# A change to a kernel

A Trainium2 kernel in raw Bass. Each change is traced through the code before it is run; then its result is given, and at the end why.

## The inputs

From the reference program:

~~~python
D_MODEL = 1024
BATCH = 1
SEQ = 512
DEPTH = 2
GRID_W = 64
CTX_LEN = 256
N_MIXERS = 2
N_FNET_LAYERS = (DEPTH + 1) // 2
N_RWKV_LAYERS = DEPTH // 2
N_VRES_LAYERS = N_RWKV_LAYERS - 1
FNET_GROUPS = 4
FNET_GROUP_DIM = D_MODEL // FNET_GROUPS
HEAD_SIZE = 64
N_HEADS = D_MODEL // HEAD_SIZE
D_DECAY_LORA = 64
D_AAA_LORA = 64
D_MV_LORA = 32
D_GATE_LORA = 128
N_DIRS = 2
N_EXPERTS = 16
D_EXPERT = 1024
CAPACITY_FACTOR = 2
NORM_EPS = 1e-6
LNX_EPS = 64e-5
HEAD_DIM = 64
N_GROUP_HEADS = 4
GROUP_WIDTH = N_GROUP_HEADS * HEAD_DIM
MIX_WIDTH = 4 * GROUP_WIDTH
MLA_Q_RANK = 256
MLA_KV_RANK = 128
MLA_NOPE = 64
MLA_ROPE = 32
MLA_V = 64
SWA_KV_HEADS = 2
SWA_WINDOW = 128
IDX_HEADS = 8
IDX_DIM = 32
DSA_TOPK = 256
FOX_HEADS = 4
D_FF = 4 * D_MODEL
ROPE_THETA = 10000.0
Q_BLOCK = 128
EPS = 1e-6
IN_WIDTH = sum(IN_SPLITS)
_drawn_inputs = setup_inputs
def setup_inputs(seed=0):
    out = dict(first_inputs(seed))
    for name, value in second_inputs(seed + 1).items():
        if name != "x":
            out[name + "_2"] = value
    return out
def setup_inputs(seed=0):
    import zlib
    import numpy as np
    out = dict(_drawn_inputs(seed))
    spreads = {}
    factors = {'ada_b': 3.033,
     'fnet_bo': 7.535,
     'rw_w1': 3.38,
     'rw_w2': 3.361,
     'rw_lnx_b': 8.0,
     'mla_q_norm_2': 8.0,
     'mla_kv_norm_2': 5.794,
     'swa_sinks_2': 8.0,
     'fox_b_f_2': 3.88}
    for name, (base, spread) in spreads.items():
        noise = np.random.default_rng([zlib.crc32(name.encode()), seed]).standard_normal(out[name].shape)
        drawn = base * np.exp(spread * noise) if base else spread * noise
        out[name] = __import__('jax').numpy.asarray(drawn.astype(out[name].dtype))
    for name, factor in factors.items():
        out[name] = (out[name] * factor).astype(out[name].dtype)
    return out
~~~

## The kernel

This version passes the check below. Parts that the changes do not touch are left out, as marked.

~~~python
import concourse.bass as bass
from concourse import mybir
from contextlib import ExitStack, contextmanager
import itertools
import math
import numpy as np
D = 1024
KT = D // 128
NX, NC = 512, 256
NE = 16
CAPX, CAPC = 2 * NX // NE, 2 * NC // NE
FILL = CAPX + CAPC
# ... lines 13 to 20 left out
HEADS = 4
# ... lines 22 to 27 left out
for _name, _w in [("c", 16), ("ada_b", 96), ("norm_g", 32), ("fnet_bo", 8), ("final_g", 8), ("mix", 48),
                  ("rwp", 81), ("router", 256), ("layer2", 54), ("final2", 8)]:
    VEC[_name] = (_n, _n + _w)
# ... lines 31 to 34 left out
for _name, _w in [("ident", 128), ("ones", 128), ("headones", 128), ("iota_row", CAPX), ("rows", 6),
                  ("chunk", 780), ("level", 12 * CH), ("strict", 2 * CH), ("incl", 2 * CH),
                   ("eye2", CH)]:
    TAB1[_name] = (_n, _n + _w)
# ... lines 39 to 42 left out
for _name, _w in [("cos64", 512), ("sin64", 512), ("cos32", 512), ("sin32", 512), ("rot64", 128), ("rot32", 128),
                  ("causal", 512), ("hide", 256), ("hidden", 512), ("upto", 512)]:
    TAB2[_name] = (_n, _n + _w)
# ... lines 46 to 49 left out
for _name, _w in [("C", 2 * 129), ("S", 2 * 128), ("cx", 2 * 257), ("cc", 129), ("sx", 2 * 255), ("sc", 127), ("alt", 386), ("w128", 1024)]:
    FN[_name] = (_n, _n + _w)
# ... lines 52 to 62 left out
for _d in range(2):
    _a = 1 - _d
    _zs = iter([("z", _a, _j) for _j in range(1, NCH)])
# ... lines 66 to 68 left out
    RK_PE += [("L", _d, _l, _g) for _l in range(LOOPED) for _g in range(2)]
# ... lines 70 to 75 left out
    _zs = iter([("z", _a, _j) for _j in range(1, NCH - 1)])
# ... lines 77 to 85 left out
    LV_DVE += [("T", _d, 0, _b) for _b in range(3)] + [("T", _d, _l, _g) for _l in range(1, LEVELS + 1) for _g in range(2)]
    LV_ACT += [("mv", _d, 2)] + [("HT", _d, _l, _g) for _l in range(1, LEVELS) for _g in range(2)]
    LV_POOL += [("ni", _d, _b) for _b in range(3)]
# ... lines 89 to 92 left out
for _name in RK_PE:
    _k, _rest = _name[0], _name[1:]
    if _k == "pre":
        RK_READ[_name] = {(1, 0)[_rest[1]]: [("act", (("pw", "pwc")[_rest[1]], _rest[0]))],
                          (5, 2)[_rest[1]]: [("act", (("pa", "pac")[_rest[1]], _rest[0]))]}
    elif _k == "z":
        RK_READ[_name] = {6: [("dve", _name)]} if _rest[1] < 11 else {}
        if _rest[1] == GC:
            RK_READ[_name][7] = [("dve", ("yf", _rest[0]))]
    elif _k == "kv":
        RK_READ[_name] = {(3, 0, 3)[_rest[1]]: [("dve", ("bc",) + _rest)]}
        if _rest[1]:
            RK_READ[_name][(None, 2, 4)[_rest[1]]] = [("dve", ("y",) + _rest)]
    elif _k in ("bc", "y"):
        RK_READ[_name] = {}
    elif _k == "sb":
        RK_READ[_name] = {_b: [("act", ("nt",) + _rest), ("act", ("ba",) + _rest)] for _b in (4, 5)}
    elif _k == "sk":
        RK_READ[_name] = {_b: [("dve", ("kt",) + _rest)] for _b in (0, 1)}
    elif _k == "L":
        _d, _l, _g = _rest
        RK_READ[_name] = {4 * _g + _b: [("lvd", ("T", _d, _l + 1, _g))] if _b < 2 else [("lva", ("HT", _d, _l + 1, _g))] for _b in range(4)}
    elif _k == "HT":
        RK_READ[_name] = {(2, 0)[_rest[2]] + _b: [("lvd", ("T", _rest[0], LEVELS, _rest[2]))] for _b in range(2)}
    else:
        _by = {"mean": ("dve", ("cen",)), "gate": ("dve", ("res",)), "x0": ("lvd", ("T", _rest[0], 0, _rest[-1]) if _k == "x0" else ())}
        _by.update({"mv": ("lva", _name)} if _rest[-1:] == (2,) else {})
        _by.update({_q: ("dve", _name) for _q in ("ar", "bonus")})
        RK_READ[_name] = {RK_BANK[_k][_rest[-1] if _rest else 0]: [_by.get(_k, ("act", _name))]}
RK_FREE, _last = {}, {}
for _before in (1, 0):
    for _name in RK_PE:
        RK_FREE[_name] = {_b: [(_e, _s, _was - _before) for _e, _s in _steps] for _b in RK_READ[_name] if _b in _last
                          for _was, _steps in [_last[_b]]}
        for _b, _steps in RK_READ[_name].items():
            _last[_b] = (_before, _steps)
def rk_count(order, p, name):
    return p * len(order) + (len(order) + place_in(order, name))
def lv_count(order, p, name):
    return p * len(order) + place_in(order, name) + LV_FIRST * (order is LV_ACT)
VARIANTS = ("mla", "swa", "fox", "dsa")
ATTENTION = [(_v, _i) for _v in VARIANTS for _i in range(NX // 128)]
AT_PE, AT_DVE, AT_ACT = [], [], []
def _index(i, half):
    return [("ix", i, h) for h in range(4 * half, 4 * half + 4)]
AT_PE += [("vtb", 0), ("vtb", 1), ("x", "cqi0"), ("x", "cqi1"), ("rot", "cqi0"), ("x", "cki"), ("rot", "cqi1"), ("x", "acq0"),
          ("rot", "cki"), ("x", "acq1")] + _index(1, 0) + [("x", "ackv")] + _index(1, 1) + [("x", "akr"), ("ss", 0), ("ss", 1)]
AT_PE += _index(2, 0) + [("x", "bk")] + _index(2, 1) + [("rot", "akr"), ("x", "bq0"), ("rot", "bk")] + _index(3, 0)
# ... lines 141 to 152 stand in the diff
AT_DVE += [("r", "qr0"), ("r", "qr1"), ("r", "bq1"), ("keep", 1), ("keep", 2), ("u", "cq0"), ("u", "cq1"), ("r", "cq0")]
# ... lines 154 to 161 stand in the diff
    AT_DVE += [("red", _u + 1, 2), ("red", _u + 1, 3)] * _more + [("ev", _u)]
TURNED = ["cqi0", "cqi1", "cki", "akr", "bk", "bq0", "qr0", "qr1", "bq1", "cq0", "cq1", "ck0", "ck1"]
AT_BANK, AT_FREE = {}, {}
# ... lines 165 to 171 stand in the diff
    if _name in (("uq", 2), ("uq", 3)):
        _by = ("dve", "u", TURNED[4 + _name[1]])
    if _k == "ss":
        _by = ("act", "root")
    AT_BANK[_name] = _b
    AT_FREE[_name] = [_read[_b]] if _b in _read else []
    _read[_b] = _by
class Steps:
    def __init__(self, order):
        self.order, self.last = order, 0
    def next(self, *name):
        at = place_in(self.order, name)
        n, self.last = at - self.last, at
        assert n > 0, name
        return n
    def one(self, *name):
        n = self.next(*name)
        assert n == 1, name
        return n
    def rest(self):
        n, self.last = len(self.order) - self.last, 0
        return n
class Tally:
    def __init__(self):
        self.n = 0
        self.loops = []
    def at(self, more=0):
        v = self.n + more
        for i, per in self.loops:
            v = i * per + v
        return v
EX_PE = {
    True: ["xs0", "xs1", "xsc", "putx", "putc", "g0", "u0", "g1", "T0", "u1", "T1", "d0", "d1",
           "sx0", "sx1", "sx2", "sx3", "sc0", "sx4", "sx5", "sx6", "sx7", "sc1"],
    False: ["xs0", "xs1", "putx", "g0", "u0", "g1", "T0", "u1", "T1", "d0", "d1"] + [f"sx{_f}" for _f in range(8)],
# ... lines 207 to 235 left out
class Side:
# ... lines 237 to 239 left out
        self.bank, self.width = 0, 8
# ... lines 241 to 248 left out
        self.bank = 0
# ... lines 250 to 273 left out
    def loop(self, name, turns):
        first = {k: t.n for k, t in self.t.items()}
        with self.eng.Fori(0, turns) as i:
            for k, t in self.t.items():
                t.loops.append((i, PER.get(name, {}).get(k, 0)))
            yield i
            for k, t in self.t.items():
                t.loops.pop()
                got = t.n - first[k]
                if got and got != PER.get(name, {}).get(k, 0):
                    self.K.wrong.add((name, k, got))
                if got:
                    t.n = first[k] + PER.get(name, {}).get(k, 0) * turns
def build(nc, slabs_d, vecs_d, tabs1_d, tabs2_d, aux_d, lora_d, x_d, ctx_d, out_d, kv_d):
    f32 = mybir.dt.float32
    ALU = mybir.AluOpType
    ACT = mybir.ActivationFunctionType
    AX = mybir.AxisListType.X
    stack = ExitStack()
    with stack:
        def sb(name, shape):
            return stack.enter_context(nc.sbuf_tensor(name, shape, f32))
        def sem(name):
            return stack.enter_context(nc.semaphore(name))
        ring = [sb(f"ring{s}", [128, KT, HALF]) for s in range(RING)]
        resx, resc = sb("resx", [128, KT, NX]), sb("resc", [128, KT, NC])
        hx, hc = sb("hx", [128, KT, NX]), sb("hc", [128, KT, NC])
        vecs, tabs1 = sb("vecs_sb", [128, NVEC]), sb("tabs1_sb", [128, NTAB1])
        mod = sb("mod", [128, 2, 6, KT, 2])
        mods = mod[:, :, :, :, :].rearrange("p l j k c -> p (l j k) c")
        cell = sb("cell", [1, 1])[:, :]
        tiny = sb("tiny", [128, 1])[:, :]
        work = sb("work", [128, WORK])
        PB = stack.enter_context(nc.psum_tensor("bank", [128, 8, 512], f32))
        P = [PB[:, i, :] for i in range(8)]
        slab_loaded = [sem(f"slab_loaded{s}") for s in range(2 * RING)]
        at_pe, at_dve, at_act, pe_steps, dve_steps = (sem(n) for n in ("at_pe", "at_dve", "at_act", "pe_steps", "dve_steps"))
        rk_pe, rk_dve, rk_act, rk_pool = (sem(n) for n in ("rk_pe", "rk_dve", "rk_act", "rk_pool"))
        kv_staged, kv_stored, k_loaded, v_loaded, g_loaded = (sem(n) for n in ("kv_staged", "kv_stored", "k_loaded", "v_loaded", "g_loaded"))
        ex_filled, ex_drained, ex_drained_act = (sem(n) for n in ("ex_filled", "ex_drained", "ex_drained_act"))
        norm_dve, norm_act, norm_pe, norm_pool = (sem(n) for n in ("norm_dve", "norm_act", "norm_pe", "norm_pool"))
        final_squared, gain_squared, final_added, final_summed = (sem(n) for n in ("final_squared", "gain_squared", "final_added", "final_summed"))
        squares_added, early_added = sem("squares_added"), sem("early_added")
        late_summed, late_copied, late_turned, late_placed, late_ready = (sem(n) for n in ("late_summed", "late_copied", "late_turned", "late_placed", "late_ready"))
        mix_filled, mix_drained = sem("mix_filled"), sem("mix_drained")
        ff_pe, ff_act, ff_drained, ff_made, ff_pool, ff_turned = (sem(n) for n in ("ff_pe", "ff_act", "ff_drained", "ff_made", "ff_pool", "ff_turned"))
        tok_filled, tok_drained, rows_stored = (sem(n) for n in ("tok_filled", "tok_drained", "rows_stored"))
        scattered, rows_back, act_steps = (sem(n) for n in ("scattered", "rows_back", "act_steps"))
        index_summed, index_ready, gathered, pool_steps = (sem(n) for n in ("index_summed", "index_ready", "gathered", "pool_steps"))
        slab_used, filled, drained, fed, mix_used = (sem(n) for n in ("slab_used", "filled", "drained", "fed", "mix_used"))
        asked, answered, tables_loaded, aux_loaded, stored = (sem(n) for n in ("asked", "answered", "tables_loaded", "aux_loaded", "stored"))
        class K:
            wrong = set()
            banks = P
        def vec(name):
            return vecs[:, VEC[name][0]:VEC[name][1]]
        def tab(name):
            return tabs1[:, TAB1[name][0]:TAB1[name][1]]
        def cut(whole, at, *shape):
            n = math.prod(shape)
            v = whole[:, at:at + n]
            if len(shape) == 2:
                v = v.rearrange("p (a b) -> p a b", a=shape[0])
            if len(shape) == 3:
                v = v.rearrange("p (a b c) -> p a b c", a=shape[0], b=shape[1])
# ... lines 339 to 501 left out
        S, o = cut(work, o, HEADS, NX), o + HEADS * NX
        PT, o = cut(work, o, HEADS, NX), o + HEADS * NX
# ... lines 504 to 541 left out
        cumk = rcf.rearrange("p (h n) -> p h n", h=HEADS)
        o = 1536
        aux = hcf[:, 0:o]
        pv, o = cut(hcf, o, 27), o + 32
        lf, o = cut(hcf, o, 4, HEADS), o + 16
        le, o = cut(hcf, o, 4, HEADS), o + 16
        sink, o = cut(hcf, o, HEADS), o + HEADS
        small, t8 = cut(hcf, o, 2), cut(hcf, o + 8, 8)
        o += 16
        lows, sums, esink = ([cut(hcf, o + at + HEADS * j, HEADS) for j in range(2)] for at in (0, 8, 16))
        rstd2, final_inv, final_root = (PT[:, j, :] for j in range(3))
        OT = hx
        VARIANTS_OUT = ("mla", "swa", "dsa", "fox")
        def span(v, i):
            return (128 * max(0, i - 1) if v == "swa" else 0), 128 * (i + 1)
        TURN = {"cqi0": (Fm, 10, 32, None), "cqi1": (Fm, 11, 32, None), "cki": (Fm, 17, 32, None), "akr": (Fm, 16, 32, None),
                "bk": (Fm, 5, 64, None), "bq0": (Fm, 3, 64, -64 ** -0.5), "bq1": (Fm, 4, 64, -64 ** -0.5),
                "qr0": (QR, 0, 32, -96 ** -0.5), "qr1": (QR, 1, 32, -96 ** -0.5), "cq0": (Fm, 6, 64, -64 ** -0.5),
                "cq1": (Fm, 7, 64, -64 ** -0.5), "ck0": (Fm, 8, 64, None), "ck1": (Fm, 9, 64, None)}
        PLAIN = {"acq0": 0, "acq1": 1, "ackv": 2, "dq0": 12, "dq1": 13, "dk0": 14, "dk1": 15}
        def rows_of(h):
            return slice(64 * (h % 2), 64 * (h % 2) + 64)
        def factors(v, h):
            return {"mla": [(QN[:, h // 2, :], KN[:, h // 2, :]), (QR[:, h // 2, :], Fm[:, 16, :])],
                    "swa": [(Fm[:, 3 + h // 2, :], Fm[:, 5, :])], "dsa": [(Fm[:, 6 + h // 2, :], Fm[:, 8 + h // 2, :])],
                    "fox": [(Fm[:, 12 + h // 2, :], Fm[:, 14 + h // 2, :])]}[v]
        def values(v, h):
            return {"mla": (VA, 64 * h), "swa": (VT, 64 * (h % 2)), "dsa": (VT, 128 + 64 * h), "fox": (VT, 384 + 64 * h)}[v]
        def at_done(engine, l, *name):
            order, count = {"pe": (AT_PE, at_pe), "dve": (AT_DVE, at_dve), "act": (AT_ACT, at_act)}[engine]
            return count, l * len(order) + place_in(order, name)
        def at_bank(*name):
            return P[AT_BANK[name]]
        CHAIN = [tuple(range(NCH)), (3, 2, 1, 0) + tuple(range(NCH - 1, 3, -1))]
        BATCHES = [slice(GC * b, GC * b + GC) for b in range(3)]
        def ex_count(order, l, i, name, first=0):
            per = {c: len(order[c]) if isinstance(order, dict) else len(order) for c in (True, False)}
            names = order[l == 0] if isinstance(order, dict) else order
            return i * per[l == 0] + (first + (NE // 2 * per[True] if l else 0) + place_in(names, name))
        def ex_pe(l, i, name):
            return ex_count(EX_PE, l, i, name)
        def ex_dve(l, i, name):
            return ex_count(EX_DVE, l, i, name, len(EX_DVE[True]))
        def ex_act(l, i, name):
            return ex_count(EX_ACT, l, i, name)
        def ex_bank(l, name):
            return P[EX_BANK[l == 0][name][0]]
        MIX = {"w": 1, "a": 4, "g": 5, "k": 2, "v": 3, "r": 0}
        LORA = [(0, NC, NX, "w"), (1, 0, NC, "w"), (2, NC, NX, "a"), (3, 0, NC, "a"), (4, NC, NX, "g")]
        WIDE = [(what, half) for what in "kvr" for half in range(2)]
        def wide(what, half):
            if what == "r":
                return [(((2, 3, 0, 1), (6, 7, 2, 3))[half][m4], m4, NC, NX) for m4 in range(4)]
            return [(2 * m4 + q, m4, at, n) for m4 in range(4) for q, (at, n) in enumerate(((NC, NX), (0, NC)))]
        DECAY = -math.exp(-0.5)
        CHUNKED = "p (c n) -> p c n"
        def rk_done(engine, p, *name):
            order = {"pe": RK_PE, "dve": RK_DVE, "act": RK_ACT, "pool": RK_POOL}[engine]
            return {"pe": rk_pe, "dve": rk_dve, "act": rk_act, "pool": rk_pool}[engine], rk_count(order, p, name)
        def lv_done(engine, p, *name):
            order = {"lvd": LV_DVE, "lva": LV_ACT, "lvp": LV_POOL}[engine]
            return {"lvd": lv_dve, "lva": lv_act, "lvp": lv_pool}[engine], lv_count(order, p, name)
        def rk_bank(*name):
# ... lines 605 to 609 left out
        def score_banks(name):
            b = {"sb": 4, "sk": 0}[name]
            return PB[:, b:b + 2, :].rearrange("p x n -> p (x n)")
        def factor_copies(name, kind):
            b, at = {"sb": 4, "sk": 0}[name], {"key": 128, "a": 384}[kind]
            return PB[:, b:b + 2, at:at + 128].rearrange("p x (c n) -> p x c n", c=2)
        PAIRED = "p (q i) n -> p q i n"
        def level_banks(kind, g):
            b = {"H": (0, 4), "HT": (2, 6), "last": (2, 0)}[kind][g]
            return PB[:, b:b + 2, 0:3 * CH].rearrange("p x (i n) -> p x i n", i=3)
# ... lines 620 to 712 left out
        def _(pe):
# ... lines 714 to 877 left out
            def moe(l, ctx):
# ... lines 879 to 949 left out
                def experts(i, by_dma=False):
# ... lines 951 to 985 left out
                    def turned(h):
                        bx = bank(f"T{h}x")
                        for q in range(4):
                            m = pe.transpose(bx[:, q * 128:(q + 1) * 128], hidx[:, q * 128:(q + 1) * 128], ident)
                        if ctx:
                            bcx = bank(f"T{h}c")
# ... lines 992 to 1125 left out
            def banks(p, *name, after=()):
# ... lines 1127 to 1129 left out
                for engine in ("dve", "act", "pool"):
                    order = {"dve": RK_DVE, "act": RK_ACT, "pool": RK_POOL}[engine]
                    last = max(((-step[1], place_in(order, step[2:])) for step in list(after) + freed if step[0] == engine), default=None)
                    if last:
                        pe.wait_ge(*rk_done(engine, p + last[0], *order[last[1] - 1]))
                for engine, order in (("lvd", LV_DVE), ("lva", LV_ACT), ("lvp", LV_POOL)):
                    last = max(((-step[1], place_in(order, step[2:])) for step in list(after) + freed if step[0] == engine), default=None)
# ... lines 1137 to 1142 left out
            def turned_inverse(p, d, b):
                out, = banks(p, "x0", d, b, after=[("lvp", 0, "ni", d, b)])
                other, = banks(p, "mv", d, b, after=[("act", 1, "vt", 1), ("dve", 1 - d, "mt", d, b)])
# ... lines 1146 to 1166 left out
            def key_sums(p, h):
                at, n = ((0, NC), (NC, NX))[h]
                out, = banks(p, "kn", h, after=[("act", 0, "kq"), *[("act", 0, "pac", 0)] * (p < 0)])
# ... lines 1170 to 1172 left out
            def head_sums(p, name, x, engine, step):
                out, = banks(p, name, after=[(engine, 0) + step])
                mm(out[:, :], headones, x, 0, 1).then_inc(rk_pe, rk.next(name))
            def gate_product(p):
                pe.wait_ge(g_loaded, p * 16 + 16)
                out, = banks(p, "gate", after=[("act", 0, "var")])
# ... lines 1179 to 1183 left out
            def looped_levels(p, d):
                ts, hs = lv_count(LV_DVE, p, ("T", d, 0, 0)), lv_count(LV_ACT, p, ("HT", d, 1, 0))
                banks(p, "L", d, 0, 0)
# ... lines 1187 to 1193 left out
                for l in range(LOOPED):
                    for g in range(2):
                        rk.one("L", d, l, g)
            def last_level(p, d, g):
                banks(p, "HT", d, LOOPED, g, after=[("lvd", 0, "T", d, LOOPED, g), ("lva", 0, "HT", d, LOOPED, g)])
                level_products(level_banks("last", g), TL, NT[d], g).then_inc(rk_pe, rk.one("HT", d, LOOPED, g))
            def chain(p, d, j):
                c = CHAIN[d][j]
                out = banks(p, "z", d, j, after=[("dve", d, "zi", d) if j == 1 else ("dve", 0, "z", d, j - 1)]
# ... lines 1203 to 1208 left out
            def scores(p, d, b, between=None):
                banks(p, "sb", d, b, after=[("pool", 0, "dec", d, b), ("dve", 0, "ara", d)])
# ... lines 1211 to 1233 left out
            def inverse_times(p, d, b):
                out, = banks(p, "wu", d, b, after=[("lvd", 0, "T", d, LEVELS, int(b > 0)), ("lva" if b == 2 else "act", 0, "mv", d, b)])
# ... lines 1236 to 1243 left out
            def chunk_products(p, d, b, beside=None):
                out, = banks(p, "ar", d, b, after=[("act", 0, "wu", d, b)] + [("pool", 0, "qm", d, b)] * (b > 0))
# ... lines 1246 to 1364 left out
            kept_warm(P[0], 1)
            gate_product(KT)
            kept_warm(P[0], 1)
            pe.wait_ge(*rk_done("dve", KT, "res"))
            me.first_bank()
            me.width = 7
            dense_summed([(Rx[:, 1:KT + 1, :], NX)], [(sqx3, P[7], NX)], 2)
            me.width = 8
            moe(1, False)
            for n, k in enumerate((0, 2, 4, 6, 7)):
                if k < 6:
                    pe.wait_ge(final_added, n + 1)
                else:
                    pe.wait_ge(final_squared, k + 1)
                m = mm(P[0][:, :], ones, sq2[:, k, :], n, 5)
            m.then_inc(norm_pe, me.add("np"))
            for n, k in enumerate((0, 2, 4, 6)):
                pe.wait_ge(final_added, n + 4)
                m = mm(P[7][:, :], ones, sq_gain[:, k, :], n, 4)
            m.then_inc(final_summed, 1)
            kept_warm(P[1], 2)
            me.t["np"].n += 1
            me.t["na"].n += 2 * KT + 1
            me.t["nd"].n += 2 * KT
            def at_ready(l, *name, after=()):
                for engine, order in (("dve", AT_DVE), ("act", AT_ACT)):
                    last = max((place_in(order, step[1:]) for step in list(after) + AT_FREE.get(name, []) if step[0] == engine), default=0)
                    if last:
                        pe.wait_ge(*at_done(engine, l, *order[last - 1]))
                pe.sem_inc(pe_steps)
                return P[AT_BANK[name]] if name in AT_BANK else None
            def at_slab():
                pe.wait_ge(slab_loaded[me.slot()], me.landed())
                return me.next_slab()
            with me.loop("layer", 2) as l:
                ak = Steps(AT_PE)
                def product(name, w, c0):
                    out = at_ready(l, "x", name)
                    for k in range(KT):
                        m = mm(out[:, :], w[:, k, c0:c0 + 128], hx[:, k, :], k, KT)
                    m.then_inc(at_pe, ak.one("x", name))
                def by_token(out, w, c0, n, tt):
                    for k in range(KT):
                        m = mm(out, hx[:, k, tt * 128:(tt + 1) * 128], w[:, k, c0:c0 + n], k, KT)
                    return m
                def rotated(name):
                    out = at_ready(l, "rot", name, after=[("dve", "u", name)])
                    mm(out[:, :], tab2(f"rot{TURN[name][2]}"), sines[TURNED.index(name) % 3], 0, 1).then_inc(at_pe, ak.one("rot", name))
                def index_scores(i, half):
                    n = 128 * (i + 1)
                    for h in range(4 * half, 4 * half + 4):
                        out = at_ready(l, "ix", i, h, after=[("dve", "r", "cki")])
                        rows = slice(32 * (h % 4), 32 * (h % 4) + 32)
                        mm(out[:, 0:n], Fm[rows, 10 + h // 4, 128 * i:128 * i + 128], Fm[rows, 17, 0:n], 0, 1).then_inc(at_pe, ak.one("ix", i, h))
                def low_rank(j):
                    out = at_ready(l, "uq", j, after=[("dve", "nrm")])
                    if j < 4:
                        for k in range(2):
                            m = mm(out[:, :], uq[:, k, j * 128:(j + 1) * 128], Fm[:, k, :], k, 2)
                    else:
                        m = mm(out[:, :], ukv[:, (j - 4) * 128:(j - 3) * 128], Fm[:, 2, :], 0, 1)
                    m.then_inc(at_pe, ak.one("uq", j))
                def forgets(h):
                    out = at_ready(l, "fg", h, after=[("dve", "lf", 2)])
# ... lines 1429 to 1431 left out
                def logits(u, pair):
                    v, i = ATTENTION[u]
                    k0, k1 = span(v, i)
                    n = k1 - k0
                    outs = [at_ready(l, "L", u, h) for h in pair]
                    parts = len(factors(v, 0))
                    for part in range(parts):
                        for out, h in zip(outs, pair):
                            q, key = factors(v, h)[part]
                            m = pe.matmul(out[:, 0:n], q[rows_of(h), 128 * i:128 * i + 128], key[rows_of(h), k0:k1], start=(part == 0), stop=(part == parts - 1 and v != "fox"))
                            if part == parts - 1 and v != "fox":
                                m.then_inc(at_pe, ak.one("L", u, h))
                    if v == "fox":
                        for out, h in zip(outs, pair):
                            pe.matmul(out[:, n - 128:n], ident, tab2("hidden")[:, 384:512], start=False, stop=True).then_inc(at_pe, ak.one("L", u, h))
                def turned(u, h):
                    v, i = ATTENTION[u]
                    k0, k1 = span(v, i)
                    out = at_ready(l, "T", u, h, after=[("act", "exp", u, h)])
                    for a in range(0, k1 - k0, 128):
                        m = pe.transpose(out[:, a:a + 128], S[:, h, a:a + 128], ident)
                    m.then_inc(at_pe, ak.one("T", u, h))
                def times_values(u, pair):
                    v, i = ATTENTION[u]
                    k0, k1 = span(v, i)
                    nk = (k1 - k0) // 128
                    out = at_ready(l, "A", u, after=[("act" if h < 2 else "dve", "pt", u, h) for h in pair])
                    for kk in range(nk):
                        for h in pair:
                            vt, vc = values(v, h)
                            m = mm(head_place(out, h), vt[:, k0 // 128 + kk, vc:vc + 64], PT[:, h, kk * 128:(kk + 1) * 128], kk, nk)
                    return m
                def head_place(out, h):
                    return out[64 * (h % 2):64 * (h % 2) + 64, 128 * (h // 2):128 * (h // 2) + 128]
                def roots_spread(u):
                    out = at_ready(l, "R", u, after=[("dve", "rs", u)])
                    for h in range(HEADS):
                        m = mm(head_place(out, h), sums[u % 2][:, h:h + 1].to_broadcast([128, 64]), ident, 0, 1)
                    m.then_inc(at_pe, ak.one("R", u))
# ... lines 1471 to 1477 left out
                for j in range(2):
                    out = at_ready(l, "vtb", j)
# ... lines 1480 to 1497 left out
                product("akr", w, 0)
                for j, tiles in enumerate(((0, 1), (2,))):
                    out = at_ready(l, "ss", j, after=[("act", "x", "ackv")])
# ... lines 1501 to 1506 left out
                rotated("akr")
# ... lines 1508 to 1511 left out
                uq = aux[:, 0:1024].rearrange("p (k n) -> p k n", k=2)
# ... lines 1513 to 1515 left out
                for j in range(2):
                    out = at_ready(l, "va", j)
# ... lines 1518 to 1522 left out
                pe.drain().then_inc(slab_used, 1)
                index_scores(3, 1)
                rotated("qr0")
                w = at_slab()
                for tt in range(4):
                    out = at_ready(l, "vta", tt)
                    by_token(out[:, :], w, 0, 512, tt).then_inc(at_pe, ak.one("vta", tt))
                    if tt == 0:
                        rotated("qr1")
                        rotated("bq1")
                    elif tt == 1:
                        forgets(0)
                        forgets(1)
                    elif tt == 2:
                        forgets(2)
                        forgets(3)
                pe.drain().then_inc(slab_used, 1)
                w = at_slab()
                product("cq0", w, 0)
                product("cq1", w, 128)
                rotated("cq0")
                product("ck0", w, 256)
                rotated("cq1")
                product("ck1", w, 384)
                pe.drain().then_inc(slab_used, 1)
                rotated("ck0")
                w = at_slab()
# ... lines 1550 to 1573 stand in the diff
                me.first_bank()
                me.width = 7
                dense_summed([(OT, NX)], [(sq2, P[7], NX)], l * 2 + 3)
                me.width = 8
                me.t["na"].n += 1
                me.t["nd"].n += 2 * KT
                pe.wait_ge(drained, me.first_bank())
                def block_of(n, a, sums, b, ready=None, turned=None, made=None, last=True):
                    def term(name, left, right, each=None):
                        count = left.shape[1]
                        for k in range(count):
                            if each:
                                each(k)
                            m = mm(ff_result(n, name), left[:, k, :], right[:, k, :], k, count)
                            if name == "p3" and k == 0 and last:
                                m.then_inc(slab_used, 1)
                        return m
                    def summed(step):
                        pe.wait_ge(ff_pool, l * (4 * FF) + (4 * n + step))
                        if turned:
                            pe.wait_ge(ff_turned, l * 4 + step)
                    if n >= 2:
                        pe.wait_ge(ff_drained, l * FF + (n - 1))
                    term("p1", a["a11"], b["b11"], ready and ready(0))
                    term("p2", a["a12"], b["b21"], ready and ready(1))
                    summed(1)
                    if made is not None:
# ... lines 1601 to 1635 left out
        def _(act):
# ... lines 1637 to 1685 left out
            def moe(l, ctx):
# ... lines 1687 to 1708 left out
                def experts(i, by_dma=False):
# ... lines 1710 to 1715 left out
                    def turned(h):
                        act.wait_ge(ex_filled, ex_pe(l, i, f"T{h}"))
                        if ctx:
# ... lines 1719 to 1725 left out
                            act.activation(hidTc[:, 4 * h:4 * h + 4, :].rearrange("p (a c) n -> p c a n", a=2),
                                           ex_bank(l, f"T{h}c")[:, 0:256].rearrange("p (c a n) -> p c a n", c=2, a=2), ACT.Copy)
                        act.activation(hidTx[:, 4 * h:4 * h + 4, :], ex_bank(l, f"T{h}x")[:, :].rearrange("p (q n) -> p q n", q=4),
# ... lines 1729 to 1766 left out
            def copied(p, dst, src, *name, scale=1.0):
                act.wait_ge(*rk_done("pe", p, *({"nt": "sb", "ba": "sb"}.get(name[0], name[0]),) + name[1:]))
# ... lines 1769 to 1835 left out
            def level_copies(p, d, l):
                for g in range(2):
                    act.wait_ge(*rk_done("pe", p, "L", d, l - 1, g))
# ... lines 1839 to 1947 left out
            with me.loop("layer", 2) as l:
# ... lines 1949 to 1952 left out
                ak = Steps(AT_ACT)
# ... lines 1954 to 1971 left out
                def exponentials(u, pair):
                    v, i = ATTENTION[u]
                    n = span(v, i)[1] - span(v, i)[0]
                    for h in pair:
                        low = lows[u % 2][:, h:h + 1]
                        act.wait_ge(*at_done("dve", l, "red", u, h))
                        if v == "swa":
                            act.activation(esink[u % 2][:, h:h + 1], pv[:, 19 + h:20 + h], ACT.Exp, bias=low)
                        act.activation(S[:, h, 0:n], at_bank("L", u, h)[:, 0:n], ACT.Exp, bias=low, scale=-1.0, accum_out=sums[u % 2][:, h:h + 1])
                        act.drain().then_inc(at_act, ak.one("exp", u, h))
                def weights_back(u, h):
# ... lines 1983 to 1985 left out
                    act.wait_ge(*at_done("pe", l, "T", u, h))
                    act.activation(copied_to, at_bank("T", u, h)[:, 0:n], ACT.Copy).then_inc(at_act, ak.one("pt", u, h))
                def roots_back(u):
                    act.wait_ge(*at_done("pe", l, "R", u))
                    if u > 0:
                        act.wait_ge(*at_done("dve", l, "ev", u - 1))
                    act.activation(spread, at_bank("R", u)[:, 0:256], ACT.Copy).then_inc(at_act, ak.one("rb", u))
# ... lines 1993 to 1998 left out
                act.activation(le, le, ACT.Ln).then_inc(at_act, ak.one("lfl"))
                squared("acq1")
                relu_of(1, 0)
                squared("ackv")
                relu_of(1, 1)
                act.wait_ge(*at_done("pe", l, "ss", 1))
                act.activation(S[:, 0, :], at_bank("ss", 0)[:, :], ACT.Ln, bias=small[:, 0:1], scale=1.0 / 256)
                act.activation(S[:, 1, :], at_bank("ss", 1)[:, :], ACT.Ln, bias=small[:, 0:1], scale=1.0 / 128)
                act.drain()
                act.activation(S[:, 0:2, :], S[:, 0:2, :], ACT.Exp, scale=-0.5).then_inc(at_act, ak.one("root"))
                relu_of(2, 0)
                relu_of(2, 1)
                relu_of(3, 0)
                for j in range(2):
                    copied(QN[:, j, :], at_bank("uq", j)[:, :], "uq", j, scale=-96 ** -0.5)
                for j in range(2):
                    copied(KN[:, j, :], at_bank("uq", 4 + j)[:, :], "uq", 4 + j)
                for j in range(2):
                    token_rows(VA, "va", j, 256)
                relu_of(3, 1)
                for tt in range(2):
                    copied(VT[:, tt, 0:512], at_bank("vta", tt)[:, :], "vta", tt)
                copied(cumk[:, 0, :], at_bank("fg", 0)[:, :], "fg", 0)
                copied(cumk[:, 1, :], at_bank("fg", 1)[:, :], "fg", 1)
                copied(VT[:, 2, 0:512], at_bank("vta", 2)[:, :], "vta", 2)
                copied(cumk[:, 2, :], at_bank("fg", 2)[:, :], "fg", 2)
# ... lines 2025 to 2032 stand in the diff
                    weights_back(u, 1)
                    if more:
                        exponentials(u + 1, (0, 1))
                    roots_back(u)
                    if more:
                        exponentials(u + 1, (2, 3))
                assert ak.rest() == 0
                tile_squares([(resx, sq2)])
                root(rstd3, [(P[7], NX)])
                me.t["nd"].n += KT
                for n in range(FF):
                    if n > FF - 4:
                        for k in (2 * (n - FF + 3), 2 * (n - FF + 3) + 1):
                            tile_square(k, [(resx, hx)])
                    act.wait_ge(ff_pe, l * FF + (n + 1))
                    if n:
                        act.wait_ge(ff_drained, l * FF + n)
                    act.activation(keep1, ff_result(n, "p1"), ACT.Copy).then_inc(ff_act, 1)
                    act.activation(keep4, ff_result(n, "p4"), ACT.Copy).then_inc(ff_act, 1)
                for k in (KT - 2, KT - 1):
                    tile_square(k, [(resx, hx)])
            root(rstd2, [(P[7], NX)])
            for k in range(KT):
                act.wait_ge(norm_dve, me.next("nd"))
                act.dma_start(out_d[128 * k:128 * k + 128, :], hx[:, k, :]).then_inc(stored, 16)
            act.wait_ge(stored, 16 * KT)
        @block.vector
        def _(v):
# ... lines 2061 to 2369 left out
            def step_of(p, d, l, g):
                v.wait_ge(*rk_done("pe", p, "L", d, l - 1, g))
# ... lines 2372 to 2589 left out
            with me.loop("layer", 2) as l:
# ... lines 2591 to 2600 left out
                def joined(name):
                    dst, j, d, scale = TURN[name]
                    v.wait_ge(*at_done("pe", l, "rot", name))
                    v.tensor_tensor(dst[:, j, :], dst[:, j, :], at_bank("rot", name)[:, :], ALU.add).then_inc(at_dve, ak.one("r", name))
# ... lines 2605 to 2622 left out
                def lowest(u, h):
# ... lines 2624 to 2626 left out
                    v.wait_ge(*at_done("pe", l, "L", u, h))
# ... lines 2628 to 2636 left out
                    bank = at_bank("L", u, h)[:, 0:n]
# ... lines 2638 to 2643 left out
                def roots_of(u):
                    v.wait_ge(*at_done("act", l, "exp", u, HEADS - 1))
# ... lines 2646 to 2649 left out
                def rows_out(u):
                    va, i = ATTENTION[u]
                    j = 2 * VARIANTS_OUT.index(va)
                    v.wait_ge(*at_done("pe", l, "A", u))
                    v.wait_ge(*at_done("act", l, "rb", u))
                    v.tensor_tensor(OT[:, j:j + 2, 128 * i:128 * i + 128], at_bank("A", u)[:, 0:256].rearrange("p (a n) -> p a n", a=2),
# ... lines 2656 to 2682 left out
                taken("akr", ("x", "akr"))
# ... lines 2684 to 2687 left out
                joined("akr")
# ... lines 2689 to 2695 left out
                taken("qr0", ("uq", 2))
                taken("qr1", ("uq", 3))
# ... lines 2698 to 2703 left out
                joined("qr1")
# ... lines 2705 to 2718 left out
                taken("ck1", ("x", "ck1"))
                joined("ck0")
                rounds(3, 3)
                joined("ck1")
                rounds(3, 3)
                hidden(3)
                for h in range(HEADS):
                    lowest(0, h)
                def weights_back(u, h):
                    va, i = ATTENTION[u]
                    n = span(va, i)[1] - span(va, i)[0]
                    v.wait_ge(*at_done("pe", l, "T", u, h))
                    v.tensor_copy(PT[:, h, 0:n], at_bank("T", u, h)[:, 0:n]).then_inc(at_dve, ak.one("pt", u, h))
                for u in range(len(ATTENTION)):
                    roots_of(u)
                    for h in range(HEADS):
# ... lines 2735 to 2987 left out
def shape_tables():
# ... lines 2989 to 3010 left out
    for d in (64, 32):
# ... lines 3012 to 3015 left out
        rot = np.zeros((128, 128))
        for r in range(128):
            if r % d < half:
                rot[r + half, r] = -1.0
            else:
                rot[r - half, r] = 1.0
        t2[f"rot{d}"] = rot
# ... lines 3023 to 3040 left out
    for name, T, at in (("x", 512, 0), ("c", 256, 257)):
        half = T // 2
        r = 1.0 / math.sqrt(T * 256)
        weight = np.where(np.arange(half) == 0, r, 2 * r)[:, None]
        put("c" + name, np.cos(angles(np.arange(half), np.arange(half + 1), T)) * weight, half + 1)
        put("s" + name, -np.sin(angles(np.arange(1, half), np.arange(1, half), T)) * 2 * r, half - 1)
        first[int(name == "c"), FN["alt"][0] + at:FN["alt"][0] + at + half + 1] = r * (-1.0) ** np.arange(half + 1)
    return pack(t1, TAB1), pack(t2, TAB2), first.astype(f)
def lay_out(i):
# ... lines 3050 to 3100 left out
    (acq, ackv, akr, bq, bk, bv, cq, ck, cv, cqi, cki, cw, dq, dk, dv, df) = cols
    swap = np.concatenate([np.arange(64 * h, 64 * h + 64) for h in (0, 2, 1, 3)])
    order = np.concatenate([dv[128:], cw, df, cqi, np.zeros(116, int), np.tile(cki, 4), acq, ackv, np.tile(akr, 4), bk, bq[swap],
# ... lines 3104 to 3126 left out
    def tiles(v):
        return v.reshape(-1, 128).T
# ... lines 3129 to 3143 left out
    return {"slabs": slabs, "vecs": vecs, "tabs1": tabs1, "tabs2": tabs2, "aux": aux, "lora": lora,
            "xT": np.ascontiguousarray(g["x"][0].T), "ctxT": np.ascontiguousarray(g["ctx"][0].T)}
def kernel(**inputs):
# ... lines 3147 to 3157 left out
    return _np.ascontiguousarray(r.results[0]["outT"].T)[None]
~~~

## The check

Each version is built for the chip and then run in the instruction-level simulator with its race detector on. The run must end, and the outputs must be finite and agree with the reference within bounds. A version can fail by a data race, a semaphore race, a deadlock, NaN or inf, wrong values, a read of memory that it has not written, or a refusal by the build. The simulator fills memory that was never written with NaN and refuses most reads of bytes that still belong to an earlier tile.

## Change 1, to the kernel above

~~~diff
--- before.py
+++ after.py
@@ -141,12 +141,11 @@
 AT_PE += [("uq", _j) for _j in range(6)] + [("va", 0), ("va", 1), ("rot", "bq0"), ("x", "bq1")] + _index(3, 1) + [("rot", "qr0")]
 AT_PE += [("vta", 0), ("rot", "qr1"), ("rot", "bq1"), ("vta", 1), ("fg", 0), ("fg", 1), ("vta", 2), ("fg", 2), ("fg", 3), ("vta", 3)]
 AT_PE += [("x", "cq0"), ("x", "cq1"), ("rot", "cq0"), ("x", "ck0"), ("rot", "cq1"), ("x", "ck1"), ("rot", "ck0"), ("x", "dq0"),
-          ("rot", "ck1"), ("x", "dq1"), ("x", "dk0"), ("x", "dk1")]
-AT_PE += [("L", 0, _h) for _h in range(HEADS)]
+          ("rot", "ck1"), ("x", "dq1")] + [("L", 0, _h) for _h in range(HEADS)] + [("x", "dk0"), ("x", "dk1")]
 AT_ACT += [("vtb", 0), ("vtb", 1), ("lfe",), ("x", "acq0"), ("lfl",), ("x", "acq1")] + _index(1, 0) + [("x", "ackv")] + _index(1, 1)
 AT_ACT += [("root",)] + _index(2, 0) + _index(2, 1) + _index(3, 0) + [("uq", 0), ("uq", 1), ("uq", 4), ("uq", 5), ("va", 0), ("va", 1)]
 AT_ACT += _index(3, 1) + [("vta", 0), ("vta", 1), ("fg", 0), ("fg", 1), ("vta", 2), ("fg", 2), ("fg", 3), ("vta", 3)]
-AT_ACT += [("x", "dq0"), ("x", "dq1"), ("x", "dk0"), ("x", "dk1")] + [("exp", 0, _h) for _h in range(HEADS)]
+AT_ACT += [("x", "dq0"), ("x", "dq1")] + [("exp", 0, _h) for _h in range(HEADS)] + [("x", "dk0"), ("x", "dk1")]
 AT_DVE += [("u", "cqi0"), ("u", "cqi1"), ("lf", 0), ("r", "cqi0"), ("u", "cki"), ("r", "cqi1"), ("lf", 1), ("r", "cki"), ("lf", 2)]
 AT_DVE += _index(1, 0) + _index(1, 1) + [("u", "akr")] + _index(2, 0) + [("u", "bk")] + _index(2, 1) + [("r", "akr"), ("nrm",)]
 AT_DVE += [("u", "bq0"), ("r", "bk")] + _index(3, 0) + [("u", "qr0"), ("u", "qr1"), ("r", "bq0"), ("u", "bq1")] + _index(3, 1)
@@ -154,8 +153,8 @@
 AT_DVE += [("u", "ck0"), ("r", "cq1"), ("u", "ck1"), ("r", "ck0"), ("r", "ck1"), ("keep", 3)] + [("red", 0, _h) for _h in range(HEADS)]
 for _u in range(len(ATTENTION)):
     _more = _u + 1 < len(ATTENTION)
-    AT_PE += [("T", _u, 0), ("T", _u, 1)] + [("L", _u + 1, 0), ("L", _u + 1, 1)] * _more + [("R", _u)]
-    AT_PE += [("T", _u, 2), ("T", _u, 3)] + [("L", _u + 1, 2), ("L", _u + 1, 3)] * _more + [("A", _u)]
+    AT_PE += [("T", _u, 0), ("T", _u, 1)] + [("L", _u + 1, 0), ("L", _u + 1, 1)] * _more
+    AT_PE += [("T", _u, 2), ("T", _u, 3), ("R", _u)] + [("L", _u + 1, 2), ("L", _u + 1, 3)] * _more + [("A", _u)]
     AT_ACT += [("pt", _u, 0), ("pt", _u, 1)] + [("exp", _u + 1, 0), ("exp", _u + 1, 1)] * _more + [("rb", _u)]
     AT_ACT += [("exp", _u + 1, 2), ("exp", _u + 1, 3)] * _more
     AT_DVE += [("rs", _u)] + [("red", _u + 1, 0), ("red", _u + 1, 1)] * _more + [("pt", _u, 2), ("pt", _u, 3)]
@@ -165,7 +164,7 @@
 _read = {}
 for _j, _name in enumerate(AT_PE):
     _k = _name[0]
-    _b = {"L": _name[-1], "T": 4 + _name[-1] % 2 if _k == "T" else 0, "A": 6, "R": 7}.get(_k, _j % 8)
+    _b = {"L": _name[-1], "T": (4, 5, 7)[(HEADS * _name[1] + _name[-1]) % 3] if _k == "T" else 0, "A": 6, "R": 6}.get(_k, _j % 8)
     _by = {"L": ("act", "exp"), "T": ("dve" if _name[-1] in (2, 3) else "act", "pt"), "A": ("dve", "ev"), "R": ("act", "rb"), "rot": ("dve", "r")}.get(_k, ("act", _k)) + _name[1:]
     if _k == "x" and _name[1] in TURNED:
         _by = ("dve", "u") + _name[1:]
@@ -1550,24 +1549,26 @@
                 product("dq0", w, 0)
                 rotated("ck1")
                 product("dq1", w, 128)
+                at_ready(l, after=[("act", "uq", 5), ("dve", "r", "qr1"), ("dve", "r", "akr")])
+                logits(0, (0, 1))
+                logits(0, (2, 3))
                 product("dk0", w, 256)
                 product("dk1", w, 384)
                 pe.drain().then_inc(slab_used, 1)
-                at_ready(l, after=[("act", "x", "dk1"), ("dve", "r", "ck1")])
-                logits(0, (0, 1))
-                logits(0, (2, 3))
                 for u in range(len(ATTENTION)):
                     more = u + 1 < len(ATTENTION)
+                    if u == 3:
+                        at_ready(l, after=[("act", "x", "dk1"), ("dve", "r", "ck1")])
                     turned(u, 0)
                     turned(u, 1)
                     if more:
                         logits(u + 1, (0, 1))
-                    roots_spread(u)
-                    times_values(u, (0, 1))
                     turned(u, 2)
                     turned(u, 3)
+                    roots_spread(u)
                     if more:
                         logits(u + 1, (2, 3))
+                    times_values(u, (0, 1))
                     times_values(u, (2, 3)).then_inc(at_pe, ak.one("A", u))
                 assert ak.rest() == 0
                 pe.wait_ge(*at_done("dve", l, "ev", len(ATTENTION) - 1))
@@ -2025,8 +2026,9 @@
                 copied(cumk[:, 3, :], at_bank("fg", 3)[:, :], "fg", 3)
                 copied(VT[:, 3, 0:512], at_bank("vta", 3)[:, :], "vta", 3)
                 for name, scale in (("dq0", -64 ** -0.5), ("dq1", -64 ** -0.5), ("dk0", 1.0), ("dk1", 1.0)):
+                    if name == "dk0":
+                        exponentials(0, range(HEADS))
                     copied(Fm[:, PLAIN[name], :], at_bank("x", name)[:, :], "x", name, scale=scale)
-                exponentials(0, range(HEADS))
                 for u in range(len(ATTENTION)):
                     more = u + 1 < len(ATTENTION)
                     weights_back(u, 0)
~~~

### Trace

1. The hunks in order.
- Order lists: `("L", 0, h)` moves before `("x","dk0"), ("x","dk1")` in AT_PE, and `("exp", 0, h)` before dk0/dk1 in AT_ACT.
- Per-unit lists: `("R", _u)` moves after `("T", _u, 3)` in AT_PE.
- Banks: T rotates over 4, 5, 7 by `(4u+h) % 3`, and R moves from bank 7 to bank 6, where A lives.
- PE body: a narrower bare `at_ready` and `logits(0, ...)` come before dk0; the old wait moves to `u == 3`; `roots_spread` and `times_values(u,(0,1))` move later.
- ACT body: `exponentials(0, range(HEADS))` runs before the dk0 copy.

2. Do the code orders match the lists that `ak.one` checks? PE issues dq0, rot ck1, dq1, L0..L3, dk0, dk1. The list has the same. In a unit with `more`, PE issues T0, T1, L0, L1, T2, T3, R, L2, L3, A; the list agrees. The first `times_values` has no increment, and only the second adds A. For u=15 both are T0, T1, T2, T3, R, A. ACT issues dq0, dq1, exp 0..3, dk0, dk1, as AT_ACT has it. DVE's list is unchanged. No assertion fires.

3. Bank numbers at the transition. Counting AT_PE from 0: the first group ends with ss1 at 21, index(2,0) takes 22-25, bk 26, index(2,1) 27-30, rot akr 31, bq0 32, rot bk 33, index(3,0) 34-37, uq 38-43, va 44-45, rot bq0 46, bq1 47, index(3,1) 48-51, rot qr0 52, and vta0 to vta3 with their companions 53-62. Then cq0 63, cq1 64, rot cq0 65, ck0 66, rot cq1 67, ck1 68, rot ck0 69, dq0 70, rot ck1 71, dq1 72, L 73-76, dk0 77, dk1 78. So dq0 is in bank 6, rot ck1 in 7, dq1 in 0, dk0 in 5 and dk1 in 6. Their predecessors give these frees:
- L(0,0) bank 0: x dq1 on ACT.
- L(0,1) bank 1: r cq0. L(0,2) bank 2: u ck0. L(0,3) bank 3: r cq1. All are on DVE.
- dk0 bank 5: r ck0. dk1 bank 6: x dq0.
Every one is an entry of AT_FREE, which `at_ready` waits on.

4. First T and R. T(0,0) in bank 4 waits for u ck1, T(0,1) in bank 5 for x dk0, T(0,2) in bank 7 for r ck1, and T(0,3) in bank 4 for pt(0,0). R(0) in bank 6 waits for x dk1. Could T(0,1) and ACT block each other? ACT runs exp 0..3, then dk0 and dk1, then pt(0,0). PE has issued dk0 and dk1 before any T, so those copies can run.

5. Early logits: are the operands ready? mla reads QN, KN, QR and `Fm[:, 16, :]`. QN comes from uq 0, 1 and KN from uq 4, 5; AT_ACT lists these in that order, so waiting for uq 5 covers all four. QR comes from `("r","qr0")` and `("r","qr1")`, adjacent in AT_DVE; `("r","akr")` is earlier still. The bare call takes the latest place per engine, which is r qr1 on DVE. The reads are ordered.

6. The delayed wait: does a unit before u=3 use something it covered? `logits(u+1)` at u=0, 1, 2 concerns units 1 to 3, all mla. Unit 4 (swa) is issued inside u=3 after that wait, so bq and bk are covered. fox (units 8-11) needs Fm 12-15 and dsa (12-15) needs Fm 6-9; both come after waits for dk1 and r ck1. VA for A(0) is written by va 0, 1, before pt(0,0) in AT_ACT, and A waits for pt(0,1).

7. Bank 6 shared by R and A. In list order the readers alternate: R(u) frees by rb(u), A(u) by ev(u). R(1) therefore waits for ev(0), and A(1) for rb(1). Both calls of `times_values` go through `at_ready(l, "A", u)`, so even the first pair's start matmul waits for rb(u). The Trainium skill's PSUM page says a first matmul clears the bits over the whole bank in its quadrants, and that two engines on one bank and quadrant collide. R's four products are single-step groups, complete and copied before A starts. The h=0 and h=1 groups are on partitions 0-63 and 64-127; the (2,3) pair starts when (0,1) has finished in queue order. Neither hazard appears.

8. Rotating T. Unit 0 uses 4, 5, 7, 4; unit 1 uses 5, 7, 4, 5; unit 15 (60-63) uses 4, 5, 7, 4. T(u,3) replaces T(u,0), freed by pt(u,0) on ACT. T(u,0) replaces T(u-1,1), on ACT. T(u,1) replaces T(u-1,2) and T(u,2) replaces T(u-1,3), both on DVE. `_by` picks dve for h in 2, 3, matching DVE's `weights_back`. For T(u,3) the ACT maximum is pt(u,0), later than exp(u,3), so both are covered.

9. Is there a cycle, middle trip u=1? DVE runs rs 1, red(2,0..1), pt(1,2..3), red(2,2..3), ev 1. ACT runs pt(1,0..1), exp(2,0..1), rb 1, exp(2,2..3). PE's T(1,2) and T(1,3) need exp(1,2..3), DVE's pt(0,3) and ACT's pt(1,0). R(1) needs rs 1 and ev 0. L(2,2) needs exp(1,2). A(1) needs rb 1 and pt(1,3). ACT reaches rb 1 through exp(2,1), which needs red(2,1) and L(2,1), issued by PE before T(1,2). red(2,2) needs L(2,2), issued before A(1). The chain moves forward, and u=15 only drops the L, red and exp parts.

10. SBUF reuse under the moved reads. PT: A(u) still precedes T(u+1,0) on PE, and the pt writers wait for T(u+1,h). Matmuls complete in order by the Trainium skill's TensorE page, so the first pair's later read of PT is safe. S: exp(u+1,h) goes through red(u+1,h) to L(u+1,h), issued after T(u,h). `sums[u % 2]` is read by R(u) and next written by exp(u+2,0), behind L(u+2,0), after R(u). `spread` keeps the ev(u-1) wait in `roots_back`.

11. First exp and first ev. exp(0,h) waits for red(0,h), which follows keep 3 on DVE, so ACT writes S no earlier relative to the DVE index work. OT is hx, read by dk0/dk1; ev(0) waits for A(0), issued after dk1. The slab is released only after dk1, by `pe.drain()`.

12. After the loop, `P[7]` takes `dense_summed`. Its last attention user is now T(15,2), read by pt(15,2), before ev 15, for which PE waits. The bare `at_ready` now runs twice per layer, adding one `pe_steps` increment. No printed line waits on `pe_steps`; omitted lines cannot be judged.

13. Weighing: no fault was found. The riskiest access is R(u) and A(u) in one bank, closed by AT_FREE (rb(u) before A(u), ev(u-1) before R(u)) and by both `times_values` calls waiting. Next is the early `logits(0)`, closed by the waits for uq 5 and r qr1. What remains is unseen use of `pe_steps` or unseen buffer aliasing. The forecast is a pass.

Verdict before the run: it passes the check (chance of passing: 89 in 100).

### Result

The version passed the check.

## Why change 1 passed

A near version failed with a data race:

~~~text
PsumBankConflict: PSUM bank conflict (core 0): Activation READ(bank) and the earlier PE WRITE(bank) both use PSUM bank 6, partitions 0-31, and nothing orders them: the earlier instruction is PE instruction #15106 and engine Activation is only synchronized with PE instructions through #15103.
Prior Instruction I-12676 :  PE Matmult out=[dt.float32@bank_set+3200:[[4096, 64], [1, 128]]] in=[dt.float32@work_set+23088:[[25344, 128], [1, 128]], dt.float32@work_set+19120:[[25344, 128], [1, 64]]] start_tensor_calc=True stop_tensor_calc=True tile_size=(128, 64) tile_position=(0, 0) 
[cut]
~~~

From that version to this one:

~~~diff
--- before.py
+++ after.py
@@ -155,5 +155,5 @@
     _more = _u + 1 < len(ATTENTION)
     AT_PE += [("T", _u, 0), ("T", _u, 1)] + [("L", _u + 1, 0), ("L", _u + 1, 1)] * _more
-    AT_PE += [("T", _u, 2), ("T", _u, 3)] + [("L", _u + 1, 2), ("L", _u + 1, 3)] * _more + [("R", _u), ("A", _u)]
+    AT_PE += [("T", _u, 2), ("T", _u, 3), ("R", _u)] + [("L", _u + 1, 2), ("L", _u + 1, 3)] * _more + [("A", _u)]
     AT_ACT += [("pt", _u, 0), ("pt", _u, 1)] + [("exp", _u + 1, 0), ("exp", _u + 1, 1)] * _more + [("rb", _u)]
     AT_ACT += [("exp", _u + 1, 2), ("exp", _u + 1, 3)] * _more
@@ -165,5 +165,5 @@
 for _j, _name in enumerate(AT_PE):
     _k = _name[0]
-    _b = {"L": _name[-1], "T": (4, 5, 7)[(HEADS * _name[1] + _name[-1]) % 3] if _k == "T" else 0, "A": 6, "R": 8}.get(_k, _j % 8)
+    _b = {"L": _name[-1], "T": (4, 5, 7)[(HEADS * _name[1] + _name[-1]) % 3] if _k == "T" else 0, "A": 6, "R": 6}.get(_k, _j % 8)
     _by = {"L": ("act", "exp"), "T": ("dve" if _name[-1] in (2, 3) else "act", "pt"), "A": ("dve", "ev"), "R": ("act", "rb"), "rot": ("dve", "r")}.get(_k, ("act", _k)) + _name[1:]
     if _k == "x" and _name[1] in TURNED:
@@ -174,6 +174,4 @@
         _by = ("act", "root")
     AT_BANK[_name] = _b
-    if _name == ("R", 0):
-        _read[8] = _read[6]
     AT_FREE[_name] = [_read[_b]] if _b in _read else []
     _read[_b] = _by
@@ -308,5 +306,4 @@
         PB = stack.enter_context(nc.psum_tensor("bank", [128, 8, 512], f32))
         P = [PB[:, i, :] for i in range(8)]
-        AT_PLACE = P + [PB[:, 6, 256:512]]
         slab_loaded = [sem(f"slab_loaded{s}") for s in range(2 * RING)]
         at_pe, at_dve, at_act, pe_steps, dve_steps = (sem(n) for n in ("at_pe", "at_dve", "at_act", "pe_steps", "dve_steps"))
@@ -574,5 +571,5 @@
             return count, l * len(order) + place_in(order, name)
         def at_bank(*name):
-            return AT_PLACE[AT_BANK[name]]
+            return P[AT_BANK[name]]
         CHAIN = [tuple(range(NCH)), (3, 2, 1, 0) + tuple(range(NCH - 1, 3, -1))]
         BATCHES = [slice(GC * b, GC * b + GC) for b in range(3)]
@@ -1395,5 +1392,5 @@
                         pe.wait_ge(*at_done(engine, l, *order[last - 1]))
                 pe.sem_inc(pe_steps)
-                return AT_PLACE[AT_BANK[name]] if name in AT_BANK else None
+                return P[AT_BANK[name]] if name in AT_BANK else None
             def at_slab():
                 pe.wait_ge(slab_loaded[me.slot()], me.landed())
@@ -1569,7 +1566,7 @@
                     turned(u, 2)
                     turned(u, 3)
+                    roots_spread(u)
                     if more:
                         logits(u + 1, (2, 3))
-                    roots_spread(u)
                     times_values(u, (0, 1))
                     times_values(u, (2, 3)).then_inc(at_pe, ak.one("A", u))
~~~

The easiest place to break is PSUM bank 6, which now holds both R and A. `"A": 6, "R": 6` gives them one key in `_read`, so the chain alternates. `("R", u)` is freed by `("act", "rb", u)`, so `at_ready(l, "A", u, ...)` makes PE wait for ACT's copy of R. `("A", u)` is freed by `("dve", "ev", u)`, so the next R waits for that.

The near version gave R the key 8, placed at `PB[:, 6, 256:512]`. That is physically bank 6, but the free list no longer linked R and A; only R(0) inherited `_read[6]`. The message shows the result: a PE write at `bank_set+3200`, which is 128 columns into bank 6 (6 × 512 = 3072), on 64 partitions. That fits `head_place(out, 2)` of an A product. It conflicts with an Activation read that is ordered only through #15103; the reader is likely `roots_back`, the ACT read of R. The columns are disjoint, yet the bank and partitions are the same. The message states this rule, and the PSUM page of the Trainium skill agrees: guard by bank and quadrant, not by address.

From T(0,3) on, each T tile in banks 4, 5 and 7 waits for the copy of the T tile three places earlier; the first three wait for the earlier readers of those banks. The early `logits(0, ...)` are covered by the waits for `("act", "uq", 5)` and `("dve", "r", "qr1")`.

On a chip. No chip run of this version is shown, and a pass in the simulator leaves that open.

The trace in hindsight. The forecast was right. Step 7 decided it: A(u) waits for rb(u), R(u) waits for ev(u-1), and both `times_values` calls go through `at_ready`. Step 8's rotation and step 3's bank numbers hold on recount: dq0 70, L 73 to 76, dk0 77 and dk1 78. Steps 10 and 11 rest partly on left-out lines: the DVE code around `keep`, where `S` and `PT` start in `work`, and the layout of `spread`. Step 12 left open who waits on `pe_steps`. The pass settles these doubts for the simulator: neither the extra increment nor any unseen aliasing broke this run.

To carry over. When PSUM tiles of different kinds are packed into one bank, check that the free list is keyed by the physical bank, so that each PE write waits for the other kind's reader even where the columns are disjoint.
